# A change to a kernel

A Trainium2 kernel in raw Bass. Each change is traced through the code before it is run; then its result is given, and at the end why.

## The inputs

From the reference program:

~~~python
D_MODEL = 1024
BATCH = 1
SEQ = 256
DEPTH = 2
N_EVEN = (DEPTH + 1) // 2
N_ODD = DEPTH // 2
N_SUB = 3
RMS_EPS = 1e-6
FFN_RES = 0.5
D_FF = ((8 * D_MODEL // 3 + 127) // 128) * 128
POOL_WINDOWS = (2, 4, 8, 16)
POOL_GROUPS = len(POOL_WINDOWS)
POOL_DIM = D_MODEL // 2
POOL_GROUP_DIM = POOL_DIM // POOL_GROUPS
D_SSM = D_MODEL
SSD_HEADDIM = 64
SSD_HEADS = D_SSM // SSD_HEADDIM
SSD_GROUPS = 2
D_STATE = 128
CONV_K = 4
CONV_DIM = D_SSM + 2 * SSD_GROUPS * D_STATE
SSD_CHUNK = 128
IN_AB = POOL_DIM + D_SSM + CONV_DIM + SSD_HEADS
OUT_AB = POOL_DIM + D_SSM
MLA_HEADS = 16
QK_NOPE = 64
QK_ROPE = 32
V_DIM = 64
Q_LORA = 768
KV_LORA = 256
IN_MLA = Q_LORA + KV_LORA + QK_ROPE
ROPE_THETA = 10000.0
Q_BLOCK = 128
DEPTH_2 = 1
MEM_LEN = 256
HEAD_DIM = 64
N_HEADS = D_MODEL // HEAD_DIM
N_KV_GROUPS = 4
HEADS_PER_GROUP = N_HEADS // N_KV_GROUPS
CMP_BLOCK = 32
CMP_STRIDE = 16
SEL_BLOCK = 64
SEL_TOP_N = 16
WINDOW = 512
SEL_Q_CHUNK = 16
CONV_CH = D_MODEL
CONV_WIDTH = 31
def setup_inputs(seed=0):
    out = dict(first_inputs(seed))
    for name, value in second_inputs(seed + 1).items():
        if name != "x":
            out[name + "_2"] = value
    return out
def setup_inputs(seed=0):
    import zlib
    import numpy as np
    out = dict(_drawn_inputs(seed))
    spreads = {}
    factors = {'pool_scale': 6.117,
     'ssd_conv_b': 7.591,
     'ssd_d': 8.0,
     'ssd_norm_g': 4.305,
     'mla_q_norm_g': 8.0,
     'mla_kv_norm_g': 8.0,
     'norm_mix_g_2': 6.385,
     'conv_dw_b_2': 11.392,
     'conv_ln_g_2': 23.351,
     'conv_ln_b_2': 21.917,
     'cmp_pos_2': 3.568,
     'norm_x_g_2': 168.146,
     'norm_ffn_g_2': 11.502,
     'final_norm_g_2': 22.836}
    for name, (base, spread) in spreads.items():
        noise = np.random.default_rng([zlib.crc32(name.encode()), seed]).standard_normal(out[name].shape)
        drawn = base * np.exp(spread * noise) if base else spread * noise
        out[name] = __import__('jax').numpy.asarray(drawn.astype(out[name].dtype))
    for name, factor in factors.items():
        out[name] = (out[name] * factor).astype(out[name].dtype)
    return out
~~~

## The kernel

This version passes the check below. Parts that the changes do not touch are left out, as marked.

~~~python
from contextlib import ExitStack
import math
import numpy as np
import concourse.bass as bass
from concourse import mybir
F32 = mybir.dt.float32
F32R = mybir.dt.float32r
I32 = mybir.dt.int32
ALU = mybir.AluOpType
ACT = mybir.ActivationFunctionType
AX = mybir.AxisListType.X
P = 128
D = 1024
L = 256
# ... lines 15 to 17 left out
FT = FF // P
FG = FT // 2
# ... lines 20 to 23 left out
MODC = 512
N_MOD = 2 * 9 * D // MODC
HEADS = 16
N_CMP = (L - 32) // 16 + 1
COLS = [("c", 8), ("mod_b", 144), ("norm_g", 48), ("pool_scale", 4), ("conv_w", 48), ("conv_b", 12),
# ... lines 29 to 40 left out
COL, NCOL = offsets(COLS)
# ... lines 42 to 49 left out
def build(nc, a):
    n_stream = N_BLOCKS
    ctx = ExitStack()
    with ctx:
        def sb(name, shape, dt=F32):
            return ctx.enter_context(nc.sbuf_tensor(name, shape, dt))
        def sem(name):
            return ctx.enter_context(nc.semaphore(name))
# ... lines 58 to 60 left out
            def up(self, by=1):
                self.n += by
                return by
# ... lines 64 to 71 left out
        g_hi = sb("g_hi", [P, 2, L], F32R)
        g_lo = sb("g_lo", [P, 2, L], F32R)
        cols = sb("cols", [P, NCOL])
        small = sb("small", [P, NSML])
        cst = sb("cst", [P, NCST])
        modc = sb("modc", [P, 144])
        sg = sb("sg", [P, 8])
        grow = sb("grow", [P, D])
# ... lines 80 to 85 stand in the diff
        gcol = sb("gcol", [P, KT])
        AW = 16464
        arena = sb("arena", [P, AW])
        ps = [ctx.enter_context(nc.psum_tensor(f"ps{i}", [P, 512], F32)) for i in range(8)]
        gate_dram = nc.dram_tensor("gate_scratch", [6, D], F32, kind="Internal").ap()
        u_dram = nc.dram_tensor("u_scratch", [HEADS, P, 384], F32, kind="Internal").ap()
        def col(name, i=0, n=1):
            return cols[:, COL[name][0] + i:COL[name][0] + i + n]
        def cs(name, lo=0, hi=None, rows=P):
            s, e = CST[name]
            return cst[0:rows, s + lo:(e if hi is None else s + hi)]
        def sm(name, lo=0, hi=None, rows=slice(0, P)):
# ... lines 98 to 108 left out
        ident = cs("ident")
        V, A, T, G = Count("vector_steps"), Count("scalar_steps"), Count("tensor_steps"), Count("pool_steps")
# ... lines 111 to 114 left out
        mod_step = sem("mod_product_added")
        gated, gate_hi, gate_lo = sem("hidden_gated"), sem("hidden_hi_done"), sem("hidden_lo_done")
# ... lines 117 to 122 stand in the diff
        block = ctx.enter_context(nc.Block())
        E, VE, TE, GE = nc.scalar, nc.vector, nc.tensor, nc.gpsimd
        blocks = {"pe": 0, "hi": 0, "lo": 0}
# ... lines 126 to 144 left out
            def _(act):
                split_hi(act, h)
# ... lines 147 to 150 left out
                def _(dve):
                    split_lo(dve, h)
# ... lines 153 to 159 left out
                def _(dve):
                    split_lo(dve, h)
# ... lines 162 to 167 left out
        def _(sp):
# ... lines 169 to 178 left out
            def one(h):
                sp.wait_ge(lo_done, h - RING + 1)
                by_tile = BY_TILE <= h < BY_TILE + 24 or Z_BY_TILE <= h < Z_BY_TILE + 8 or LATENT <= h < LATENT + 8
                if by_tile:
                    base = BY_TILE if h >= BY_TILE else LATENT if h >= LATENT else Z_BY_TILE
                    first, tile = h - (h - base) % 8, (h - base) % 8
# ... lines 185 to 215 left out
        def _(pool):
            for dst, src in ((cols[:, :], a["cols"]), (cst[:, :], a["const"])):
                pool.dma_start(dst, src).then_inc(first_in.sem, first_in.up(16))
# ... lines 219 to 222 left out
            for dst, src in ((rowv[:, :], a["rows"][0:1, :].to_broadcast([P, 48])), (posi[:, :], a["positions"])):
                pool.dma_start(dst, src).then_inc(inputs.sem, inputs.up(16))
# ... lines 225 to 234 stand in the diff
            return c % 3 if isinstance(c, int) and c < PRE else 1
        def mod_load(act, half, c, extra=0):
            if isinstance(c, int) and c < 3:
                pass
            elif isinstance(c, int) and c <= PRE:
                act.wait_ge(mod_step, max((c - 3) * 8 + 4 * half + 4, extra))
            else:
                act.wait_ge(mod_step, c * 8 + 4 * (half - 1))
            pair = mod_pair(c)
            act.dma_start(mraw[pair][half], (a["mod_w"][c, half, :, :] if isinstance(c, int) else
                          a["mod_w"][bass.ds(c, 1), half, :, :].rearrange("a p n -> p (a n)"))
                          .rearrange("p (t n) -> p t n", t=4)).then_inc(mod_landed[pair][half], 16)
        def mod_landings(c):
# ... lines 248 to 254 stand in the diff
                if t == 0:
                    dve.wait_ge(mod_landed[mod_pair(c)][half], mod_landings(c))
# ... lines 257 to 263 stand in the diff
                    VE.scalar_tensor_tensor(out=total, in0=w, scalar=cact[:, k:k + 1], in1=total,
                                              op0=ALU.mult, op1=ALU.add).then_inc(mod_step, 1)
        def mod_turn(pe, c, first=False, place=0):
            pe.wait_ge(mod_step, c * 8 + 8)
            if not first:
                pe.wait_ge(mod_added, c)
            total = modp_first[c] if first else modp
            for j in range(4):
# ... lines 272 to 279 stand in the diff
            sums = ps[7][:, place:place + 256].rearrange("p (a b) -> p a b", b=64)[:, :, 0]
            VE.tensor_tensor(modc[:, sl], sums, cols[:, bl], ALU.add).then_inc(mod_added, 1)
        @block.scalar
        def _(act):
# ... lines 284 to 286 left out
            act.wait_ge(first_in.sem, first_in.n)
# ... lines 288 to 313 left out
        def normalize(src, dst, src_ready, landed_first=None, scale_after=0):
            pooled = {}
            halves = (slice(0, 512), slice(512, 1024))
            for q in range(QT):
# ... lines 318 to 327 left out
                def _(pool):
                    pool.wait_ge(A.sem, A.n)
                    GE.tensor_scalar(st[:, 8 + q:9 + q], st[:, 2 * q:2 * q + 1], st[:, 2 * q + 1:2 * q + 2], EPS,
                                       ALU.add, ALU.add).then_inc(G.sem, G.up())
                    pool.wait_ge(G.sem, G.n)
                    GE.tensor_tensor(st[:, 16 + q:17 + q], st[:, 8 + q:9 + q], st[:, 60:61], ALU.pow).then_inc(G.sem, G.up())
                pooled[q] = G.n
            @block.vector
            def _(dve):
                if scale_after:
                    dve.wait_ge(first_in.sem, first_in.n)
# ... lines 339 to 360 left out
        def _(act):
            split_hi(act, 2)
        @block.vector
        def _(dve):
            for c in range(2, PRE):
                mod_products(dve, c, range(KT), first=True)
            split_lo(dve, 2)
        bias_at = bias_products()
        @block.tensor
        def _(pe):
            pe.wait_ge(first_in.sem, first_in.n)
# ... lines 372 to 379 left out
        def _(dve):
            dve.wait_ge(mod_cols, PRE)
            VE.tensor_tensor(modc[:, 0:4 * PRE], ps[7][:, :].rearrange("p (a b) -> p a b", b=32)[:, :, 0], col("mod_b", 0, 4 * PRE), ALU.add).then_inc(mod_added, PRE)
        @block.scalar
        def _(act):
            for half in range(2):
# ... lines 386 to 391 stand in the diff
            def square(q, f):
                fs = slice(f * 512, (f + 1) * 512)
# ... lines 394 to 401 left out
            def root(q):
                @block.gpsimd
                def _(pool):
                    pool.wait_ge(A.sem, pooled[q])
                    GE.tensor_scalar(st[:, 8 + q:9 + q], st[:, 2 * q:2 * q + 1], st[:, 2 * q + 1:2 * q + 2], EPS,
                                       ALU.add, ALU.add).then_inc(G.sem, G.up())
                    pool.wait_ge(G.sem, G.n)
                    GE.tensor_tensor(st[:, 16 + q:17 + q], st[:, 8 + q:9 + q], st[:, 60:61], ALU.pow).then_inc(G.sem, G.up())
# ... lines 410 to 415 left out
            def _(act):
                act.wait_ge(G.sem, rooted[0])
                E.activation(rstd_diag[:, 0, :], ident, ACT.Copy, scale=st[:, 16:17]).then_inc(A.sem, A.up())
            diag_at[0] = (ready[0, 1], A.n)
            square(1, 1)
            root(1)
# ... lines 422 to 428 stand in the diff
                VE.tensor_scalar(rstd_diag[:, 1, :], ident, st[:, 17:18], None, ALU.mult).then_inc(V.sem, V.up())
# ... lines 430 to 434 left out
        def turn(src, n_kt, segs=None, scale=None, shift=None, kt0=0, dst=None, ready=None, done=False, mods_before=0, early=4,
# ... lines 436 to 448 left out
            elif segs:
# ... lines 450 to 459 left out
                def _(dve):
                    dve.wait_ge(A.sem, A.n)
                    for q in range(QT):
                        for s, (b, e) in enumerate(segs):
                            i = q * n + s
                            VE.tensor_scalar(st[:, 8 + i:9 + i], st[:, i:i + 1], 1.0 / (e - b), EPS,
                                               ALU.mult, ALU.add).then_inc(V.sem, V.up())
                @block.gpsimd
                def _(pool):
                    pool.wait_ge(V.sem, V.n)
                    GE.tensor_tensor(st[:, 16:16 + 2 * n], st[:, 8:8 + 2 * n],
                                       st[:, 60:61].to_broadcast([P, 2 * n]), ALU.pow).then_inc(G.sem, G.up())
# ... lines 472 to 487 left out
            def in_bank(kt):
                if by_tokens:
                    place = in_bank_of[kt]
                else:
                    place = 4 + kt if kt < 4 else 6 + kt % 2
                return ps[place][:, 0:L]
            in_bank_of = (4, 5, 0, 1, 6, 7, 2, 3) if early == 4 else (2, 4, 0, 1, 6, 7, 5, 3)
            def transpose_tile(kt, qs):
                @block.tensor
                def _(pe):
# ... lines 498 to 502 left out
                    if late_mod is not None and kt == 5 and qs[0] == 1:
                        pe.wait_ge(mod_added, late_mod + 1)
                    if mods_before and kt == (5 if by_tokens else 3) and qs[0] == 0:
                        pe.wait_ge(mod_added, mods_before)
# ... lines 507 to 528 left out
            def empty_tile(kt):
                bank, slot = in_bank(kt), pair_slot(kt)[:, (kt % 2) * L:(kt % 2 + 1) * L]
                if kt % 2 == 0:
                    @block.vector
                    def _(dve):
# ... lines 534 to 543 left out
                        else:
                            VE.tensor_scalar(slot, bank, scale(kt), shift(kt), ALU.mult, ALU.add).then_inc(V.sem, V.up())
# ... lines 546 to 574 left out
                def _(dve):
                    dve.wait_ge(A.sem, hi_step[kt])
                    VE.tensor_tensor(lo2, src2, hi2.bitcast(F32), ALU.subtract).then_inc(V.sem, V.up())
                kt_ready[kt0 + kt] = kt_ready[kt0 + kt + 1] = (V.n, hi_step[kt])
            if by_tokens:
                for kt in range(n_kt):
                    transpose_tile(kt, (0,))
                if late_mod is not None:
                    @block.tensor
                    def _(pe):
                        pe.wait_ge(V.sem, added[QT - 1, 1])
# ... lines 586 to 592 stand in the diff
                columns_at = columns()
            for kt in range(0, n_kt, 2):
# ... lines 595 to 612 left out
            def _(dve):
                dve.wait_ge(A.sem, A.n)
                VE.tensor_tensor(t_lo[:, kt:kt + n, :].rearrange("p a b -> p (a b)"), src,
                                   t_hi[:, kt:kt + n, :].rearrange("p a b -> p (a b)").bitcast(F32), ALU.subtract).then_inc(V.sem, V.up())
# ... lines 617 to 619 left out
        def gate_row(kind):
# ... lines 621 to 624 left out
            def _(pool):
                pool.wait_ge(mod_added, min(N_MOD, kind[0] // 4 + 2))
                pool.wait_ge(V.sem, V.n)
                GE.tensor_scalar(gcol[:, :], modc[:, kind[0]:kind[0] + 8], float(kind[1]), None, ALU.mult).then_inc(G.sem, G.up())
# ... lines 629 to 631 left out
                pool.dma_start(grow[:, :], line.to_broadcast([P, D])).then_inc(row_landed, 16)
# ... lines 633 to 803 left out
        def ffn(call, n_mod, mod0, residual, next_mod=None):
            h0 = blocks["pe"]
            assert blocks["hi"] == h0 + RING
            hb = 2 * FG * call
# ... lines 808 to 816 stand in the diff
                    pe.wait_ge(A.sem, kt_ready[k][1])
                    for j in (0, 2):
                        if k == 0:
                            pe.wait_ge(lo_done, h0 + j + 1)
                            if call > 0:
# ... lines 822 to 826 left out
                for t in range(2):
                    for which in range(2):
# ... lines 829 to 835 left out
                        for k in range(0 if which else split, KT):
                            if split and j == 0:
                                pe.wait_ge(V.sem, kt_ready[k][0])
                                pe.wait_ge(A.sem, kt_ready[k][1])
# ... lines 840 to 845 stand in the diff
                        for f, t in ((0, 0), (1, 0), (0, 1), (1, 1)) if q == 0 else ((0, 0), (0, 1), (1, 0), (1, 1)):
                            j = 4 + t
# ... lines 848 to 853 left out
                            if q == 1 and f == 1:
                                last.then_inc(used, 1)
# ... lines 856 to 864 stand in the diff
                    pe.wait_ge(lo_done, h0 + j + 1 + RING * i)
                    pe.wait_ge(gate_lo, hb + t + 1 + 2 * i)
                    for q in range(QT):
                        qs = slice(q * P, (q + 1) * P)
                        for f in range(2):
                            fs = slice(f * 512, (f + 1) * 512)
                            last = triple(ps[2 * q + f][:, :], g_hi[:, t, qs], g_lo[:, t, qs],
# ... lines 872 to 879 stand in the diff
                    if h + RING * i >= n_stream:
                        return
# ... lines 882 to 887 left out
            def lo_next(dve, i, j, static):
                h = h0 + j + RING
                if static:
# ... lines 891 to 893 left out
                    return
                s = slot(j)
# ... lines 896 to 904 stand in the diff
                    E.activation(g_hi[:, t, :], act_s[:, t, L:2 * L], ACT.Copy).then_inc(gate_hi, 1)
                    hi_next(act, i, 2 * t + 1, static)
                    if mod is not None and more:
                        mod_load(act, t, mod + 1)
                if not (static and i == FG - 1):
                    hi_next(act, i, 4, static)
                    hi_next(act, i, 5, static)
            def dve_body(dve, i, static, mod):
# ... lines 913 to 924 stand in the diff
                    dve.wait_ge(gate_hi, hb + t + 1 + 2 * i)
                    VE.tensor_tensor(g_lo[:, t, :], act_s[:, t, L:2 * L], g_hi[:, t, :].bitcast(F32),
                                     ALU.subtract).then_inc(gate_lo, 1)
# ... lines 928 to 936 stand in the diff
                        lo_next(dve, i, 2 * t + 1, static)
                late = static and i == FG - 1
# ... lines 939 to 949 stand in the diff
                        pe.wait_ge(V.sem, V0)
# ... lines 951 to 967 stand in the diff
                        with dve.Fori(lo, hi) as i:
# ... lines 969 to 974 stand in the diff
                return None
            if n_mod:
                blocks["hi"] = h0 + RING
                emit(0, 1, with_mod)
                if n_mod == FG:
                    emit(1, FG - 1, with_mod)
                    if residual is not None:
# ... lines 982 to 1003 left out
        def add_residual(kind):
            for q in range(QT):
                for f in range(2):
                    @block.vector
                    def _(dve):
# ... lines 1009 to 1016 left out
                        if kind is not None:
# ... lines 1018 to 1022 left out
                            VE.tensor_tensor(x[:, q, fs], x[:, q, fs], product[:, f, :], ALU.add).then_inc(V.sem, V.up())
                        else:
                            VE.tensor_tensor(x[:, q, fs], x[:, q, fs], ps[2 * q + f][:, :], ALU.add).then_inc(V.sem, V.up())
                        x_ready[q, f] = V.n
        def norm_x(gain, mods=None, ready=None, mods_before=0, early=4, late_mod=None, late_load=False, busy=0,
                   after_squares=None):
            if mods is not None:
                sh, sc = mods
                before = A.n
                def gain_and_scale():
                    @block.vector
                    def _(dve):
# ... lines 1035 to 1037 left out
                        dve.wait_ge(mod_added, (max(sh, sc) + 8) // 4)
                        VE.scalar_tensor_tensor(out=sg[:, :], in0=modc[:, sc:sc + 8], scalar=1.0, in1=gain(0, 8),
                                                  op0=ALU.add, op1=ALU.mult).then_inc(V.sem, V.up())
# ... lines 1041 to 1057 left out
        up = ar(6180, 4, 272)
# ... lines 1059 to 1067 left out
        narrow_product(16, ps[2], ahead=4)
        narrow_at, dt_read = A.n, [0]
        @block.gpsimd
        def _(pool):
            pool.wait_ge(T.sem, T.n)
            pool.wait_ge(used, blocks["pe"])
            GE.memset(xb[:, :, 0:3], 0.0).then_inc(G.sem, G.up())
            GE.memset(up[:, :, 0:16], 0.0).then_inc(G.sem, G.up())
        gate_row((mod_at(0, 5), 1.0))
        def step_sizes():
            at = T.n
            @block.vector
            def _(dve):
                dve.wait_ge(T.sem, at)
                for q in range(QT):
                    VE.tensor_tensor(dtr[:, q, :], ps[7][:, q * 16:(q + 1) * 16], rowv[:, 0:16], ALU.add).then_inc(V.sem, V.up())
# ... lines 1084 to 1093 left out
            def _(act):
                act.wait_ge(V.sem, V.n)
                E.activation(dte, dtu, ACT.Exp).then_inc(A.sem, A.up())
                E.activation(alog, rowv[:, 16:32], ACT.Exp).then_inc(A.sem, A.up())
            @block.vector
            def _(dve):
                dve.wait_ge(A.sem, A.n)
                VE.tensor_scalar(dtu, dte, 1.0, None, ALU.add).then_inc(V.sem, V.up())
            @block.scalar
            def _(act):
                act.wait_ge(V.sem, V.n)
                E.activation(dtv, dtu, ACT.Ln).then_inc(A.sem, A.up())
            @block.vector
            def _(dve):
                dve.wait_ge(A.sem, A.n)
                VE.tensor_tensor(dtm, dtm, dtv, ALU.add).then_inc(V.sem, V.up())
                VE.tensor_scalar(adt, dtu, -1.0, None, ALU.add).then_inc(V.sem, V.up())
# ... lines 1111 to 1155 left out
            def _(act):
                act.wait_ge(V.sem, tapped[pair])
                E.activation(xc[:, 2 * pair:2 * pair + 2, :], xc[:, 2 * pair:2 * pair + 2, :], ACT.Silu).then_inc(A.sem, A.up())
# ... lines 1159 to 1196 left out
            def _(act):
                act.wait_ge(V.sem, small_at["sums"])
                E.activation(dend, dend, ACT.Exp).then_inc(A.sem, A.up())
# ... lines 1200 to 1210 left out
            def _(act):
                act.wait_ge(T.sem, at)
                E.activation(btok[:, :, :].rearrange("p a b -> p (a b)"), ps[6][:, 0:2 * P], ACT.Copy).then_inc(A.sem, A.up())
# ... lines 1214 to 1239 left out
            def _(dve):
                dve.wait_ge(T.sem, at - 1)
                dve.wait_ge(A.sem, narrow_at)
                VE.tensor_copy(cbt, ps[7][:, :]).then_inc(V.sem, V.up())
            small_at["cb"] = V.n
            @block.scalar
            def _(act):
                act.wait_ge(T.sem, at)
                for g in range(2):
                    E.activation(state[:, g * 512:(g + 1) * 512], ps[2 + g][:, :], ACT.Copy).then_inc(A.sem, A.up())
# ... lines 1250 to 1252 left out
        for pair in range(8):
            bank = ps[4 + pair % 2]
            for half in range(2):
                h = blocks["pe"]
                blocks["pe"] += 1
                sl = h % RING
# ... lines 1259 to 1295 left out
        def _(act):
            act.dma_start(u_dram, u_keep[:, :].unsqueeze(1)
                          .to_broadcast([HEADS, P, 384])).then_inc(scratch.sem, scratch.up(16))
# ... lines 1299 to 1322 left out
        def z_half():
# ... lines 1324 to 1330 left out
            sl = h % RING
# ... lines 1332 to 1357 left out
        def place(n):
# ... lines 1359 to 1442 left out
        def gating(quad):
            bank, two = ps[4 + quad % 2], slice(2 * quad, 2 * quad + 2)
            @block.vector
            def _(dve):
                dve.wait_ge(T.sem, y_at[2 * quad + 1])
                for i in range(2):
                    t = 2 * quad + i
                    VE.scalar_tensor_tensor(out=xc[:, t, :], in0=xc[:, t, :], scalar=dcol[:, t:t + 1],
                                            in1=bank[:, i * L:(i + 1) * L], op0=ALU.mult, op1=ALU.add).then_inc(V.sem, V.up())
# ... lines 1452 to 1457 left out
            def _(act):
                act.wait_ge(V.sem, gated_at[quad])
                E.activation(zT[:, two, :], xc[:, two, :], ACT.Square).then_inc(A.sem, A.up())
# ... lines 1461 to 1513 left out
        def group_sums():
# ... lines 1515 to 1527 left out
            def _(dve):
                dve.wait_ge(T.sem, at)
                VE.tensor_scalar(wide, ps[7][:, :].rearrange("p (a b) -> p a b", b=P)[:, :, 0], 1.0 / 512, EPS, ALU.mult,
                                 ALU.add).then_inc(V.sem, V.up())
            at = V.n
            @block.gpsimd
            def _(pool):
                pool.wait_ge(V.sem, at)
                GE.tensor_tensor(root, wide, st[:, 60:61].to_broadcast([P, 4]), ALU.pow).then_inc(G.sem, G.up())
# ... lines 1537 to 1567 left out
                def _(dve):
                    dve.wait_ge(A.sem, y_hi[quad])
                    VE.tensor_tensor(t_lo[:, two, :], xc[:, two, :], t_hi[:, two, :].bitcast(F32), ALU.subtract).then_inc(V.sem, V.up())
                for k in (2 * quad, 2 * quad + 1):
                    kt_ready[k] = (V.n, y_hi[quad])
        between = [0]
        def beside():
            between[0] += 1
            if between[0] == 1:
                group_sums()
            if between[0] == 2:
                group_scale()
                mod_first(PRE + FG)
# ... lines 1581 to 1587 stand in the diff
        meanwhile.clear()
        mod_first(PRE + FG + 1, place_free=True, halves=(0,))
        add_residual((mod_at(0, 5), 1.0))
        norm_x(lambda k, n: col("norm_g", 16 + k, n), (mod_at(0, 6), mod_at(0, 7)), late_mod=PRE + FG, late_load=True, busy=4)
        ffn(1, FG, PRE + FG + 1, (mod_at(0, 8), 0.5), next_mod=PRE + 2 * FG + 1)
        norm_x(lambda k, n: col("norm_g", 24 + k, n), (mod_at(1, 0), mod_at(1, 1)), late_mod=PRE + 2 * FG, late_load=True, busy=7)
        ffn(2, N_MOD - PRE - 2 * FG - 1, PRE + 2 * FG + 1, (mod_at(1, 2), 0.5))
# ... lines 1595 to 1610 left out
        narrow_product(32, ps[2], ahead=4)
        narrow_at = A.n
        @block.vector
        def _(dve):
# ... lines 1615 to 1625 left out
            for q in range(QT):
                VE.tensor_scalar(ang[:, q, :], cs("invf"), posf[:, q:q + 1], None, ALU.mult).then_inc(V.sem, V.up())
            dve.wait_ge(V.sem, V.n)
            VE.tensor_scalar(rnd, ang, 1.0 / TWO_PI, big, ALU.mult, ALU.add).then_inc(V.sem, V.up())
            dve.wait_ge(V.sem, V.n)
            VE.tensor_scalar(rnd, rnd, -big, None, ALU.add).then_inc(V.sem, V.up())
            for c in parts:
                dve.wait_ge(V.sem, V.n)
                VE.scalar_tensor_tensor(out=ang, in0=rnd, scalar=-c, in1=ang, op0=ALU.mult, op1=ALU.add).then_inc(V.sem, V.up())
# ... lines 1635 to 1637 left out
            VE.scalar_tensor_tensor(out=rnd, in0=ang, scalar=math.pi / 2, in1=rnd, op0=ALU.add, op1=ALU.add).then_inc(V.sem, V.up())
# ... lines 1639 to 1643 left out
        def _(act):
            act.wait_ge(V.sem, angles_at)
            E.activation(sinr, ang, ACT.Sin).then_inc(A.sem, A.up())
            E.activation(cosr, rnd, ACT.Sin).then_inc(A.sem, A.up())
        turns_at = A.n
        def rope(dve, src, q, heads, out1, out2):
# ... lines 1650 to 1659 left out
            VE.tensor_tensor(out2, t[2], t[3], ALU.add).then_inc(V.sem, V.up())
# ... lines 1661 to 1679 left out
            def _(act):
                act.wait_ge(used, done)
                E.activation(squared[:, i, :], ps[4 + i][:, :], ACT.Square).then_inc(A.sem, A.up())
# ... lines 1683 to 1697 left out
        def root_of(mean, root):
            at = V.n
            @block.gpsimd
            def _(pool):
                pool.wait_ge(V.sem, at)
                GE.tensor_tensor(root, mean, st[:, 60:61].to_broadcast([P, 2]), ALU.pow).then_inc(G.sem, G.up())
            return G.n
        def root_on_all_rows(root, bank, root_at, rows):
# ... lines 1706 to 1714 left out
            def _(act):
                act.wait_ge(T.sem, at)
                E.activation(rows, bank, ACT.Copy).then_inc(A.sem, A.up())
            return A.n
        def scale_pair(i, rows, rows_at, slot):
            done = blocks["pe"]
            @block.vector
            def _(dve):
                dve.wait_ge(A.sem, rows_at)
                for t in range(2):
                    gain = col("kv_norm", t) if i == 0 else col("q_norm", 2 * i - 2 + t)
                    VE.scalar_tensor_tensor(out=latent[:, i, t * L:(t + 1) * L], in0=ps[4 + i][:, t * L:(t + 1) * L],
                                            scalar=gain, in1=rows, op0=ALU.mult, op1=ALU.mult).then_inc(V.sem, V.up())
            scaled = V.n
            @block.scalar
            def _(act):
                act.wait_ge(V.sem, scaled)
                act.wait_ge(used, tiles_used[0] if i else done)
                E.activation(t_hi[:, slot:slot + 2, :].rearrange("p a b -> p (a b)"), latent[:, i, :], ACT.Copy).then_inc(A.sem, A.up())
# ... lines 1734 to 1756 left out
        def _(dve):
            dve.wait_ge(T.sem, kv_sums)
            VE.tensor_scalar(kv_mean, sums_of(ps[1], 0), 1.0 / 256, EPS, ALU.mult, ALU.add).then_inc(V.sem, V.up())
# ... lines 1760 to 1783 left out
        def _(pe):
            pe.wait_ge(V.sem, kt_ready[8][0])
        early_sums = token_sums((1, 2), ps[4], 0)
        @block.vector
        def _(dve):
            dve.wait_ge(T.sem, early_sums)
            VE.tensor_scalar(q_early, sums_of(ps[4], 0), 1.0 / 768, EPS, ALU.mult, ALU.add).then_inc(V.sem, V.up())
# ... lines 1791 to 1863 left out
            def _(dve):
                dve.wait_ge(A.sem, kept)
                q3 = qm[:, q, :].rearrange("p (h d) -> p h d", d=96)
                rope(dve, q3[:, lo:hi, 64:96], q, hi - lo, q3[:, lo:hi, 64:80], q3[:, lo:hi, 80:96])
# ... lines 1868 to 1930 left out
            def _(act):
                act.wait_ge(T.sem, prepped[h])
                E.activation(qk[0:96, h % 2, :], ps[4][0:96, :], ACT.Copy).then_inc(A.sem, A.up())
# ... lines 1934 to 1946 left out
        def softmax(h):
            sl = act_s[:, h % 2, 0:384]
# ... lines 1949 to 1964 left out
        def turn_weights(h):
            sl = act_s[:, h % 2, 0:384]
# ... lines 1967 to 1974 left out
            def _(act):
                act.wait_ge(T.sem, turned_p[h])
                E.activation(tmp[:, h % 2, 0:384], ps[6][:, 0:384], ACT.Copy).then_inc(A.sem, A.up())
# ... lines 1978 to 2012 left out
            def _(act):
                act.wait_ge(T.sem, at)
                act.wait_ge(used, done)
                E.activation(t_hi[:, slot, :], ps[4][:, 0:L], ACT.Copy).then_inc(A.sem, A.up())
            hi_at = A.n
            @block.vector
            def _(dve):
                dve.wait_ge(A.sem, hi_at)
                VE.tensor_tensor(t_lo[:, slot, :], ps[4][:, 0:L], t_hi[:, slot, :].bitcast(F32), ALU.subtract).then_inc(V.sem, V.up())
# ... lines 2022 to 2129 left out
            def _(act):
                act.wait_ge(T.sem, position_at)
                E.activation(position_sum, ps[5][0:64, 0:128].rearrange("p (k c) -> p k c", c=64)[:, :, 59],
                             ACT.Copy).then_inc(A.sem, A.up())
# ... lines 2134 to 2152 left out
        narrow_product(48, ps[2], ahead=4)
# ... lines 2154 to 2182 left out
            def _(dve):
                dve.wait_ge(A.sem, A.n)
                VE.tensor_tensor(cin[:, pair, 30:286], bank[:, 0:L], s, ALU.mult).then_inc(V.sem, V.up())
# ... lines 2186 to 2212 left out
        def _(pool):
            pool.wait_ge(V.sem, V.n)
            pool.wait_ge(A.sem, A.n)
            GE.memset(act_s[:, :, :], 0.0).then_inc(G.sem, G.up())
# ... lines 2217 to 2282 left out
        for which in range(2):
# ... lines 2284 to 2313 left out
        def fill_half():
# ... lines 2315 to 2323 left out
            sl = h % RING
# ... lines 2325 to 2358 left out
                def _(act):
                    split_hi(act, ahead)
# ... lines 2361 to 2366 left out
                def _(dve):
                    split_lo(dve, ahead)
        @block.tensor
        def _(pe):
            keep_busy(ps[6], 7)
            pe.wait_ge(A.sem, kcmp_at[0])
# ... lines 2373 to 2408 left out
        def _(act):
            act.wait_ge(V.sem, V.n)
            E.activation(pn, pn, ACT.Exp).then_inc(A.sem, A.up())
# ... lines 2412 to 2527 left out
            def _(act):
                act.wait_ge(T.sem, turned_n[n])
                E.activation(tmp[:, n % 2, 0:3 * P], ps[4 + n % 2][:, 0:3 * P], ACT.Copy).then_inc(A.sem, A.up())
            pt_kept[n] = A.n
        def pass_values(n):
            pr, h, br = head_of(n)
            g, bank = h // 4, ps[6 + pr % 2]
            rows = slice(64 * (h % 2), 64 * (h % 2) + 64)
# ... lines 2536 to 2549 left out
            def _(act):
                act.wait_ge(T.sem, pv_done[4 * pr + 3])
                E.activation(qT[:, pr, :], ps[6 + pr % 2][:, 0:L], ACT.Copy).then_inc(A.sem, A.up())
# ... lines 2553 to 2569 left out
            def _(dve):
                dve.wait_ge(T.sem, sums_done[0])
                VE.tensor_scalar(mean, sum_bank(0)[:, 0:L], 1.0 / D, None, ALU.mult).then_inc(V.sem, V.up())
# ... lines 2573 to 2583 left out
            def _(act):
                act.wait_ge(V.sem, at)
                E.activation(by_pair(square, pr), by_pair(cv, pr), ACT.Square).then_inc(A.sem, A.up())
# ... lines 2587 to 2600 left out
            def _(dve):
                dve.wait_ge(T.sem, at)
                VE.tensor_scalar(wide, sum_bank(1)[:, 0:QT * P].rearrange("p (a b) -> p a b", b=P)[:, :, 0], 1.0 / D, EPS, ALU.mult, ALU.add).then_inc(V.sem, V.up())
# ... lines 2604 to 2606 left out
            def _(pool):
                pool.wait_ge(V.sem, at)
                GE.tensor_tensor(root, wide, st[:, 60:62], ALU.pow).then_inc(G.sem, G.up())
# ... lines 2610 to 2624 left out
            def _(dve):
                dve.wait_ge(T.sem, at)
                VE.tensor_copy(rstd, bank[:, L:2 * L]).then_inc(V.sem, V.up())
# ... lines 2628 to 2630 left out
            def _(dve):
                dve.wait_ge(V.sem, sum_read[7])
                VE.tensor_tensor(by_pair(cv, pr), by_pair(cv, pr), rstd.unsqueeze(1).to_broadcast([P, 2, L]),
                                   ALU.mult).then_inc(V.sem, V.up())
# ... lines 2635 to 2655 left out
            def _(dve):
                dve.wait_ge(A.sem, conv_hi[pr])
                VE.tensor_tensor(t_lo[:, two, :], cv[:, two, :], t_hi[:, two, :].bitcast(F32), ALU.subtract).then_inc(V.sem, V.up())
# ... lines 2659 to 2694 left out
                def _(act):
                    E.activation(by_pair(v, pr), by_pair(v, pr), ACT.Sigmoid).then_inc(A.sem, A.up())
                if v is gattn:
                    @block.vector
                    def _(dve):
                        dve.wait_ge(A.sem, A.n)
                        VE.tensor_tensor(by_pair(gattn, pr), by_pair(gattn, pr), by_pair(qT, pr), ALU.mult).then_inc(V.sem, V.up())
# ... lines 2702 to 2706 left out
        for pr in range(4):
            bank = ps[4 + pr]
            for half in range(2):
                h = blocks["pe"]
                blocks["pe"] += 1
                sl = h % RING
# ... lines 2713 to 2745 left out
                def _(dve):
                    dve.wait_ge(A.sem, y_hi[pr])
                    VE.tensor_tensor(t_lo[:, to, :], gattn[:, two, :], t_hi[:, to, :].bitcast(F32), ALU.subtract).then_inc(V.sem, V.up())
# ... lines 2749 to 2778 left out
        def _(pe):
            pe.wait_ge(later.sem, later.n)
# ... lines 2781 to 2916 left out
            def _(act):
                act.wait_ge(T.sem, x_turned[h])
                E.activation(tmp[:, h % 2, :], ps[7][:, :], ACT.Copy).then_inc(A.sem, A.up())
# ... lines 2920 to 3102 left out
    back = 255 - np.arange(512)
# ... lines 3104 to 3108 left out
def kernel(**inputs):
# ... lines 3110 to 3112 left out
    mod = i["mod_w"].reshape(2, 2, 4, P, 18, MODC).transpose(0, 4, 1, 3, 2, 5).reshape(N_MOD, 2, P, 4 * MODC)
# ... lines 3114 to 3128 left out
~~~

## The check

Each version is built for the chip and then run in the instruction-level simulator with its race detector on. The run must end, and the outputs must be finite and agree with the reference within bounds. A version can fail by a data race, a semaphore race, a deadlock, NaN or inf, wrong values, a read of memory that it has not written, or a refusal by the build. The simulator fills memory that was never written with NaN and refuses most reads of bytes that still belong to an earlier tile.

## Change 1, to the kernel above

~~~diff
--- before.py
+++ after.py
@@ -80,6 +80,8 @@
         cact = sb("cact", [P, KT])
         biasc = sb("biasc", [P, QT, 16, HEADS])
         st = sb("st", [P, 64])
+        same_lane = sb("same_lane", [P, 4, 32])
+        mod_lanes, mod_sum = sb("mod_lanes", [P, 16]), sb("mod_sum", [P, 4])
         rowv = sb("rowv", [P, 48])
         posi = sb("posi", [P, QT], I32)
         u_keep = sb("u_keep", [16, 384])
@@ -117,6 +119,8 @@
         silu_done = sem("silu_done")
         gate_stored, row_landed = sem("gate_line_stored"), sem("gate_row_landed")
         mod_cols, mod_added = sem("mod_columns"), sem("mod_added")
+        mod_swapped, mod_summed, mod_gathered = sem("mod_blocks_swapped"), sem("mod_lanes_summed"), sem("mod_lanes_gathered")
+        mod_taken = sem("mod_sum_taken")
         inputs, later, scratch, stored = Count("inputs_landed"), Count("rows_landed"), Count("scratch_stored"), Count("output_stored")
         biasld, first_in = Count("bias_landed"), Count("columns_and_constants_landed")
         small_in, x_in, onehot_in = Count("small_weights_landed"), Count("x_landed"), Count("onehots_landed")
@@ -225,10 +229,16 @@
             GE.memset(relx[32:33, :], NEG).then_inc(G.sem, G.up())
             pool.wait_ge(G.sem, G.n)
             GE.memset(st[:, 60:62], -0.5).then_inc(G.sem, G.up())
+            pool.wait_ge(first_in.sem, first_in.n)
+            lanes = [cs("ident", 32 * g, 32 * g + 32).unsqueeze(1).to_broadcast([P, 4, 32]) for g in range(4)]
+            GE.tensor_tensor(same_lane[:, :, :], lanes[0], lanes[1], ALU.add).then_inc(G.sem, G.up())
+            for g in (2, 3):
+                pool.wait_ge(G.sem, G.n)
+                GE.tensor_tensor(same_lane[:, :, :], same_lane[:, :, :], lanes[g], ALU.add).then_inc(G.sem, G.up())
             pool.wait_ge(mod_landed[1][1], 16)
             pool.dma_start(small[:, :], a["small"]).then_inc(small_in.sem, small_in.up(16))
         PRE = 4
-        modp = ar(1616, MODC)
+        modp, mod_swap = ar(1616, MODC), ar(2128, MODC)
         modp_first = [modp, tmp[:, 0, :], tmp[:, 1, :], act_s[:, 0, :]]
         mraw = [[ar(2128 + (2 * pair + half) * 4 * MODC, 4, MODC) for half in range(2)] for pair in range(3)]
         def mod_pair(c):
@@ -248,7 +258,7 @@
             if isinstance(c, int) and c < PRE:
                 return 16 * (c // 3 + 1)
             return c * 16 - 16 * (PRE - 2)
-        def mod_products(dve, c, ks, first=False):
+        def mod_products(dve, c, ks, turns=PRE, first=False):
             for k in ks:
                 half, t = k // 4, k % 4
                 w = mraw[mod_pair(c)][half][:, t, :]
@@ -257,7 +267,9 @@
                 total = modp_first[c] if first else modp
                 if k == 0:
                     if not first:
-                        dve.wait_ge(mod_cols, c)
+                        dve.wait_ge(mod_cols, turns)
+                        if not isinstance(c, int) or c > turns:
+                            dve.wait_ge(mod_swapped, c - turns)
                     VE.tensor_scalar(total, w, cact[:, k:k + 1], None, ALU.mult).then_inc(mod_step, 1)
                 else:
                     dve.wait_ge(mod_step, c * 8 + k)
@@ -272,8 +284,38 @@
                 at, wide = (32 * (4 * c + j), 32) if first else (place + 64 * j, 64)
                 last = TE.matmul(ps[7][:, at:at + wide], total[:, j * P:(j + 1) * P], cs("ones", 0, wide), start=True, stop=True)
             last.then_inc(mod_cols, 1)
-        def mod_add(dve, c, place=0):
-            dve.wait_ge(mod_cols, c + 1)
+        def mod_fold(dve, c, turns):
+            n = c - turns
+            dve.wait_ge(mod_step, c * 8 + 8)
+            VE.transpose(mod_swap, modp).then_inc(mod_swapped, 1)
+            dve.wait_ge(mod_swapped, n + 1)
+            if not isinstance(n, int) or n:
+                dve.wait_ge(mod_gathered, n)
+            VE.tensor_reduce(mod_lanes[:, :], mod_swap.rearrange("p (b r) -> p b r", r=32), AX, ALU.add).then_inc(mod_summed, 1)
+        def mod_gather(pe, c, turns):
+            n = c - turns
+            pe.wait_ge(mod_summed, n + 1)
+            pe.wait_ge(mod_added, c)
+            TE.matmul(ps[7][:, 0:16], same_lane[:, :, :].rearrange("p a b -> p (a b)"), mod_lanes[:, :],
+                      start=True, stop=True).then_inc(mod_gathered, 1)
+        def mod_take(act, c, turns):
+            n = c - turns
+            act.wait_ge(mod_gathered, n + 1)
+            if not isinstance(n, int) or n:
+                act.wait_ge(mod_added, c)
+            for g in range(4):
+                rows = slice(32 * g, 32 * g + 32)
+                last = E.activation(mod_sum[rows, :], ps[7][rows, g:16:4], ACT.Copy)
+            last.then_inc(mod_taken, 1)
+        def mod_place(pool, c, turns):
+            n = c - turns
+            pool.wait_ge(mod_taken, n + 1)
+            sl = slice(c * 4, c * 4 + 4) if isinstance(c, int) else bass.ds(c * 4, 4)
+            bl = slice(COL["mod_b"][0] + c * 4, COL["mod_b"][0] + c * 4 + 4) if isinstance(c, int) \
+                else bass.ds(c * 4 + COL["mod_b"][0], 4)
+            GE.tensor_tensor(modc[:, sl], mod_sum[:, :], cols[:, bl], ALU.add).then_inc(mod_added, 1)
+        def mod_add(dve, c, turns, place=0):
+            dve.wait_ge(mod_cols, turns + 1)
             sl = slice(c * 4, c * 4 + 4) if isinstance(c, int) else bass.ds(c * 4, 4)
             bl = slice(COL["mod_b"][0] + c * 4, COL["mod_b"][0] + c * 4 + 4) if isinstance(c, int) \
                 else bass.ds(c * 4 + COL["mod_b"][0], 4)
@@ -386,6 +428,7 @@
                 mod_load(act, half, PRE, extra=8 * PRE)
         rstd_diag = ar(XN - 256, QT, P)
         junk = ar(XN, 2 * QT, 512)
+        turns_at = {PRE + FG - 1: PRE, PRE + FG: PRE + 1, PRE + 2 * FG: PRE + 2}
         def squares(src, ready, late_mod=None):
             pooled, rooted, diag_at = {}, {}, {}
             start = A.n
@@ -422,7 +465,7 @@
             if late_mod is not None:
                 @block.vector
                 def _(dve):
-                    mod_products(dve, late_mod, (6, 7))
+                    mod_products(dve, late_mod, (6, 7), turns_at[late_mod])
             @block.vector
             def _(dve):
                 dve.wait_ge(G.sem, rooted[1])
@@ -586,7 +629,7 @@
                         mod_turn(pe, late_mod, place=L)
                     @block.vector
                     def _(dve):
-                        mod_add(dve, late_mod, place=L)
+                        mod_add(dve, late_mod, turns_at[late_mod], place=L)
                     if late_load:
                         mod_first(late_mod + 1, place_free=True, halves=(1,))
             if columns is not None:
@@ -808,9 +851,10 @@
             A0, V0 = A.n, V.n
             fresh = turned["at"] == (V.n, A.n)
             late_mod = n_mod == FG
+            turns = (PRE, PRE + 2, PRE + 3, None, None)[call]
             def slot(j):
                 return (h0 + j) % RING
-            def pe_body(pe, i, first, last_body, mod):
+            def pe_body(pe, i, first, last_body, owes):
                 split = KT // 2 if first and fresh else 0
                 for k in range(split):
                     pe.wait_ge(V.sem, kt_ready[k][0])
@@ -840,6 +884,8 @@
                             last = triple(ps[4 + t][:, which * L:(which + 1) * L], t_hi[:, k, :], t_lo[:, k, :],
                                           wh[:, k, :], wl[:, k, :], True, k == 0, k == KT - 1)
                         last.then_inc(used, 1)
+                        if owes is not None and j == 0:
+                            mod_gather(pe, owes, turns)
                 if last_body:
                     for q in range(QT):
                         qs = slice(q * P, (q + 1) * P)
@@ -856,9 +902,6 @@
                             elif t == 1:
                                 last.then_inc(T.sem, T.up())
                                 acc_step[q, f] = T.n
-                        if q == 0:
-                            if mod is not None and not late_mod and not first:
-                                mod_turn(pe, mod)
                     return
                 for t in range(2):
                     j = 4 + t
@@ -872,8 +915,6 @@
                                           w_hi[:, slot(j), fs], w_lo[:, slot(j), fs], False,
                                           first and t == 0, last_body and t == 1)
                     last.then_inc(used, 1)
-                    if t == (1 if first else 0) and mod is not None:
-                        mod_turn(pe, mod)
             def hi_next(act, i, j, static):
                 h = h0 + j + RING
                 if static:
@@ -896,9 +937,11 @@
                 dve.wait_ge(hi_done, h + 1 + RING * i)
                 VE.tensor_tensor(w_lo[:, s, :], raw[:, s, :], w_hi[:, s, :].bitcast(F32),
                                  ALU.subtract).then_inc(lo_done, 1)
-            def act_body(act, i, static, mod, more):
+            def act_body(act, i, static, mod, more, owes):
                 for t in range(2):
                     hi_next(act, i, 2 * t, static)
+                    if owes is not None and t == 0:
+                        mod_take(act, owes, turns)
                     act.wait_ge(used, h0 + 2 * t + 2 + RING * i)
                     E.activation(act_s[:, t, 0:L], ps[4 + t][:, 0:L], ACT.Silu).then_inc(silu_done, 1)
                     act.wait_ge(gated, hb + t + 1 + 2 * i)
@@ -913,12 +956,11 @@
                 opening = static and i == 0
                 for t in range(2):
                     if mod is not None and not opening:
-                        mod_products(dve, mod, range(4 * t, 4 * t + 2))
+                        mod_products(dve, mod, range(4 * t, 4 * t + 2), turns)
                     if not (opening and t == 1):
                         lo_next(dve, i, 2 * t, static)
-                    gate_first = t == 1 and static and i == FG - 1
-                    if mod is not None and not gate_first and not opening:
-                        mod_products(dve, mod, range(4 * t + 2, 4 * t + 4))
+                    if mod is not None and t == 0 and not opening:
+                        mod_products(dve, mod, range(4 * t + 2, 4 * t + 4), turns)
                     dve.wait_ge(silu_done, hb + t + 1 + 2 * i)
                     VE.tensor_tensor(act_s[:, t, L:2 * L], ps[4 + t][:, L:2 * L], act_s[:, t, 0:L],
                                      ALU.mult).then_inc(gated, 1)
@@ -928,9 +970,9 @@
                     if opening and t == 1:
                         lo_next(dve, i, 2, static)
                     if mod is not None and opening:
-                        mod_products(dve, mod, range(4 * t, 4 * t + 4))
-                    if mod is not None and gate_first and not late_mod:
-                        mod_products(dve, mod, range(4 * t + 2, 4 * t + 4))
+                        mod_products(dve, mod, range(4 * t, 4 * t + 4), turns)
+                    if mod is not None and t == 1 and not opening and not (late_mod and static and i == FG - 1):
+                        mod_products(dve, mod, range(4 * t + 2, 4 * t + 4), turns)
                     if t == 1 and static and i == FG - 1 and residual is not None:
                         lo_owed.append(h0 + 3 + RING * (i + 1))
                     else:
@@ -939,11 +981,14 @@
                 if not late:
                     lo_next(dve, i, 4, static)
                 if mod is not None and not (late and late_mod):
-                    mod_add(dve, mod)
+                    mod_fold(dve, mod, turns)
                 if not late:
                     lo_next(dve, i, 5, static)
+            def owed_of(i):
+                return i + mod0 - 1
             def emit(lo, hi, mod_of):
                 loop = hi - lo > 1
+                owing = 0 < lo and n_mod and lo <= n_mod
                 @block.tensor
                 def _(pe):
                     if lo == 0 and not fresh:
@@ -951,17 +996,17 @@
                         pe.wait_ge(A.sem, A0)
                     if loop:
                         with pe.Fori(lo, hi) as i:
-                            pe_body(pe, i, False, False, mod_of(i))
+                            pe_body(pe, i, False, False, owed_of(i) if owing else None)
                     else:
-                        pe_body(pe, lo, lo == 0, lo == FG - 1, mod_of(lo))
+                        pe_body(pe, lo, lo == 0, lo == FG - 1, owed_of(lo) if owing else None)
                 @block.scalar
                 def _(act):
                     if loop:
                         with act.Fori(lo, hi) as i:
-                            act_body(act, i, False, mod_of(i), True)
+                            act_body(act, i, False, mod_of(i), True, owed_of(i) if owing else None)
                     else:
                         m = mod_of(lo)
-                        act_body(act, lo, True, m, m is not None and lo + 1 < n_mod)
+                        act_body(act, lo, True, m, m is not None and lo + 1 < n_mod, owed_of(lo) if owing else None)
                 @block.vector
                 def _(dve):
                     if loop:
@@ -969,6 +1014,14 @@
                             dve_body(dve, i, False, mod_of(i))
                     else:
                         dve_body(dve, lo, True, mod_of(lo))
+                if owing:
+                    @block.gpsimd
+                    def _(pool):
+                        if loop:
+                            with pool.Fori(lo, hi) as i:
+                                mod_place(pool, owed_of(i), turns)
+                        else:
+                            mod_place(pool, owed_of(lo), turns)
             def with_mod(i):
                 return i + mod0
             def no_mod(i):
@@ -1581,7 +1634,7 @@
             if between[0] in (7, 8, 9):
                 @block.vector
                 def _(dve):
-                    mod_products(dve, PRE + FG, range(2 * between[0] - 14, 2 * between[0] - 12))
+                    mod_products(dve, PRE + FG, range(2 * between[0] - 14, 2 * between[0] - 12), turns_at[PRE + FG])
         turned["at"] = (V.n, A.n)
         meanwhile.append(beside)
         rows_product(12, D, kind=(mod_at(0, 5), 1.0), put_off=True, tile_of=lambda k: 8 + k if k < 4 else k - 4)
~~~

### Trace

1. Hunks in order.
- Buffers: `same_lane` [128,4,32], `mod_lanes` [128,16] and `mod_sum` [128,4], about 592 bytes a partition.
- Semaphores: `mod_swapped`, `mod_summed`, `mod_gathered`, `mod_taken`.
- Pool prologue: builds `same_lane` from `ident`.
- `mod_swap = ar(2128, MODC)`: arena columns 2128 to 2640.
- `mod_products` takes `turns`; its k=0 waits change.
- `mod_fold` (DVE), `mod_gather` (PE, `ps[7][:, 0:16]`), `mod_take` (ACT), `mod_place` (Pool); `mod_add` takes `turns`.
- `turns_at` is defined and used in `squares`, `turn` and `beside`.
- `ffn`: `turns` by call, gather after tile j=0, both `mod_turn` calls removed, take in `act_body`, products 6 and 7 after the gate, fold in place of add, `owed_of` and `owing`, and a Pool loop.

2. Constants. D_FF is 22*128, so FG = 11; N_MOD = 36; PRE = 4. Chunks 0 to 3 come first. The later calls give ffn 1 chunks 16 to 26 and ffn 2 n_mod = 9, chunks 27 to 35. With `turns_at` naming 14 as late, call 0 holds 4 to 14. Chunk 15 is done beside the mixer.

3. Do the `turns` numbers count `mod_cols`? It is raised PRE = 4 times first, then by `mod_turn` of 14 (5), 15 (6) and 26 (7). Before 14 it is 4, before 15 it is 5, before 16 to 26 it is 6, before 27 it is 7. The table (4, 6, 7) and `turns_at` {14:4, 15:5, 26:6} match. Folds before a chunk must equal c - turns: chunk 4 gives 0; 14 gives 10 (4 to 13); 15 gives 10; 16 gives 10; 26 gives 20; 27 gives 20; 35 gives 28. All agree.

4. Is the arithmetic right? The 32x32 block transpose gives `mod_swap[32a+r, 32b+s] = modp[32a+s, 32b+r]`. The reduction over s leaves `mod_lanes[32a+r, b]`, the sum over one partition block of column 32b+r. `same_lane[k, m]` is 1 where k and m agree modulo 32, so the matmul gives row m, column b the full sum of column 32b + m%32. Row 32g+r wants column 128j+32g+r, that is b = 4j+g, and `ps[7][rows, g:16:4]` takes g, g+4, g+8, g+12. Correct, bias added once by Pool.

5. Operands. PE writes PSUM; ACT reads PSUM at partitions 0, 32, 64 and 96; Pool touches SBUF only, since `mod_sum` carries the value out of PSUM. The vector transpose and reduction work in SBUF, the reduction along the free dimension. The Trainium skill does not say which argument order the builder's `tensor_reduce` wants.

6. Does PE read `same_lane` before Pool is done? Gather waits only on `mod_summed` and `mod_added`. `squares` makes DVE wait `G.sem` at `rooted[1]`, a count later than the `same_lane` increments, and DVE then raises `mod_summed`. The order carries over provided norm code like this precedes ffn 0; `normalize` likewise drives `G.sem` roots, though its DVE waits are partly left out. The ident load is covered by `pool.wait_ge(first_in.sem, first_in.n)`, and each in-place add waits `G.n`.

7. Does `mod_swap` overlap live data? It lies on `mraw[0][0]` (2128 to 4176). `mod_pair` gives pair 0 only to chunks 0 and 3; chunks from 4 on use pair 1 (6224 to 10320). DVE read chunk 3 long before the first fold, and no later load aims at pair 0. Other arena tenants of 2128 to 2640 during an ffn are in left-out lines.

8. `modp` reuse. First products of chunk 5 wait `mod_swapped` 1; chunk 14 waits 10. `mod_fold` waits `mod_step` c*8+8 before reading `modp`. The reduction waits `mod_swapped` n+1 for its input, and `mod_gathered` n before overwriting `mod_lanes`. Chunk 4 skips the latter, correctly.

9. The handoff per trip, call 0. Trip 0 folds chunk 4. Trip 1 owes 1+4-1 = 4: PE waits `mod_summed` 1 and `mod_added` 4; ACT waits `mod_gathered` 1; Pool waits `mod_taken` 1 and raises `mod_added` to 5. Trip 5 owes 8: `mod_added` 8 holds after 7 was placed. Trip 10 owes 13, and late chunk 14 goes through `mod_turn`, which waits `mod_added` 14. In call 2, a trip with lo = 9 owes 35 under `lo <= n_mod`, and lo = 10 owes nothing. The emit lines for that call are left out; FG-1 = 10 leaves room only for a single trip 9.

10. Can this cycle? PE in trip i waits the fold of trip i-1. That fold waits the gather of trip i-1, issued after its first tile. DVE needs nothing from PE's trip i to reach it. ACT's take comes after `hi_next(0)` and needs the gather after tile 0; PE's gather does not need that take, only the previous one through `mod_added`. Products 6 and 7 now follow `gate_lo`; ACT's half-1 load waits mod_step c*8 after its `gate_hi`, which DVE has already been given, so DVE proceeds.

11. Pool now also produces `mod_added`. Could a Pool wait precede its own producer? `gate_row` waits kind//4+2: with eight columns a kind, residual (0,8) needs 18, and (1,2) needs 24. In ffn the residual branch of a full call stands after `emit(1, FG - 1)`, when Pool has issued places up to mod0+9: 25 for call 1. Call 2 starts at 27. The mixer's gate (0,5) needs 12, after ffn 0. No self-wait.

12. `mod_added` has increments from Pool and DVE. Are they ordered? DVE's add of 14 follows a `mod_turn` that waited 14; Pool's place of 16 follows a gather that waited 16. Each increment is chained after the last.

13. PSUM bank 7. Each gather waits `mod_added` c, implying ACT's earlier read ended through `mod_taken` and Pool. The transposes after an ffn write bank 7: ACT's last take precedes its `silu` and `gate_hi` in that trip, DVE turns `gate_hi` into `gate_lo`, and PE waits `gate_lo`. Before the ffn, PE waits `kt_ready` of all tiles, so emptying reads are over.

14. `mod_take` raises `mod_taken` only on the fourth activation, while Pool reads all of `mod_sum`. The Trainium skill describes ScalarE's queue as strict FIFO and says an engine-attached update fires on completion, so the fourth's completion stands behind the other three. ACT's rewrite waits `mod_added` c.

15. `turns_at` is rebound later by `turns_at = A.n`. Is the dictionary gone when it is indexed? All indexing is for late chunks 14, 15 and 26, in blocks emitted before that line; afterwards `late_mod` is None in the printed calls.

16. Weighing. No fault was followed to failure. The riskiest new access is Pool's read of `mod_sum` after four writes with one increment, closed by `last.then_inc(mod_taken, 1)` on a FIFO engine; next are the unseen arena tenants under `mod_swap`. The forecast is a pass, with the remaining doubt on a race there or a builder refusal.

Verdict before the run: it passes the check (chance of passing: 74 in 100).

### Result

The version passed the check. It also gave the right result on a Trainium2 chip.

## Why change 1 passed

A near version was refused by the build:

~~~text
AssertionError: matmul: the stationary operand (lhsT) lowers to [[32, 128], [0, 4], [1, 32]], which must be a [K, M] pattern with exactly one free dimension (got 3 dims including the partition dim); slice or rearrange lhsT so its free dims merge (the compiler back end: "RHS AP can only have one free dimension")
  line 982, in emit: @block.tensor
  line 989, in _: pe_body(pe, i, False, False, owed_of(i) if owing else None)
  line 880, in pe_body: mod_gather(pe, owes, turns)
  line 297, in mod_gather: TE.matmul(ps[7][:, 0:16], same_lane[:, :].unsqueeze(1).to_broadcast([P, 4, 32]), mod_lanes[:, :],
~~~

From that version to this one (the hunks that bear on the fault; 3 others are left out):

~~~diff
--- before.py
+++ after.py
@@ -81,6 +81,6 @@
         biasc = sb("biasc", [P, QT, 16, HEADS])
         st = sb("st", [P, 64])
-        same_lane = sb("same_lane", [P, 32])
-        mod_lanes = sb("mod_lanes", [P, 16])
+        same_lane = sb("same_lane", [P, 4, 32])
+        mod_lanes, mod_sum = sb("mod_lanes", [P, 16]), sb("mod_sum", [P, 4])
         rowv = sb("rowv", [P, 48])
         posi = sb("posi", [P, QT], I32)
@@ -230,8 +231,9 @@
             GE.memset(st[:, 60:62], -0.5).then_inc(G.sem, G.up())
             pool.wait_ge(first_in.sem, first_in.n)
-            GE.tensor_tensor(same_lane[:, :], cs("ident", 0, 32), cs("ident", 32, 64), ALU.add).then_inc(G.sem, G.up())
+            lanes = [cs("ident", 32 * g, 32 * g + 32).unsqueeze(1).to_broadcast([P, 4, 32]) for g in range(4)]
+            GE.tensor_tensor(same_lane[:, :, :], lanes[0], lanes[1], ALU.add).then_inc(G.sem, G.up())
             for g in (2, 3):
                 pool.wait_ge(G.sem, G.n)
-                GE.tensor_tensor(same_lane[:, :], same_lane[:, :], cs("ident", 32 * g, 32 * g + 32), ALU.add).then_inc(G.sem, G.up())
+                GE.tensor_tensor(same_lane[:, :, :], same_lane[:, :, :], lanes[g], ALU.add).then_inc(G.sem, G.up())
             pool.wait_ge(mod_landed[1][1], 16)
             pool.dma_start(small[:, :], a["small"]).then_inc(small_in.sem, small_in.up(16))
@@ -295,16 +297,22 @@
             pe.wait_ge(mod_summed, n + 1)
             pe.wait_ge(mod_added, c)
-            TE.matmul(ps[7][:, 0:16], same_lane[:, :].unsqueeze(1).to_broadcast([P, 4, 32]), mod_lanes[:, :],
+            TE.matmul(ps[7][:, 0:16], same_lane[:, :, :].rearrange("p a b -> p (a b)"), mod_lanes[:, :],
                       start=True, stop=True).then_inc(mod_gathered, 1)
+        def mod_take(act, c, turns):
+            n = c - turns
+            act.wait_ge(mod_gathered, n + 1)
+            if not isinstance(n, int) or n:
+                act.wait_ge(mod_added, c)
+            for g in range(4):
+                rows = slice(32 * g, 32 * g + 32)
+                last = E.activation(mod_sum[rows, :], ps[7][rows, g:16:4], ACT.Copy)
+            last.then_inc(mod_taken, 1)
         def mod_place(pool, c, turns):
             n = c - turns
-            pool.wait_ge(mod_gathered, n + 1)
+            pool.wait_ge(mod_taken, n + 1)
             sl = slice(c * 4, c * 4 + 4) if isinstance(c, int) else bass.ds(c * 4, 4)
             bl = slice(COL["mod_b"][0] + c * 4, COL["mod_b"][0] + c * 4 + 4) if isinstance(c, int) \
                 else bass.ds(c * 4 + COL["mod_b"][0], 4)
-            for g in range(4):
-                rows = slice(32 * g, 32 * g + 32)
-                last = GE.tensor_tensor(modc[rows, sl], ps[7][rows, g:16:4], cols[rows, bl], ALU.add)
-            last.then_inc(mod_added, 1)
+            GE.tensor_tensor(modc[:, sl], mod_sum[:, :], cols[:, bl], ALU.add).then_inc(mod_added, 1)
         def mod_add(dve, c, turns, place=0):
             dve.wait_ge(mod_cols, turns + 1)
~~~

It could most easily have broken at the stationary operand of `mod_gather`. The near version kept `same_lane` as [P, 32] and passed `same_lane[:, :].unsqueeze(1).to_broadcast([P, 4, 32])` to the matmul. The message names that pattern: `[[32, 128], [0, 4], [1, 32]]`. The step of 0 cannot merge with the inner run of 32, so two free dimensions remain, and the rule, which comes from the message, allows exactly one.

The passing version stores the four copies in `sb("same_lane", [P, 4, 32])`. Its rows are 128 contiguous elements, so `same_lane[:, :, :].rearrange("p a b -> p (a b)")` lowers to one free dimension. The repeat now sits only in `lanes`, as inputs to Pool additions, which the build accepted.

The near version held a second fault that its message does not reach: `mod_place` gave Pool `ps[7][rows, g:16:4]`. The Trainium skill's PSUM page says GpSimd cannot touch PSUM and that the compiler back end's verifier refuses such an operand, so a refusal there is likely, but not run. Now `mod_take` copies those columns on ScalarE into `mod_sum`, and Pool reads `mod_sum[:, :]` from SBUF.

The arithmetic holds too: partition 32g+r takes columns g, g+4, g+8 and g+12.

The trace in hindsight. The forecast was right. Step 5 decided half of it: "Pool touches SBUF only" closes the near version's PSUM read. No step looks at the free dimensions of the matmul's lhsT, the point of the message; step 4 checks only its values. Step 11's "25" holds as a `mod_added` count; the last chunk placed by then is 24. The other recounted numbers hold: 592 bytes, 22 tiles, 36 chunks, and folds 0, 10, 10, 10, 20, 20, 28. Steps 6, 7, 9 and 11 lean on left-out lines. Step 14 infers completion order from a strict FIFO queue, more than the page states. Step 15 assumes that block bodies run when they are declared. The pass settles the arena doubt of step 7 and the `tensor_reduce` order of step 5 for this version.

To carry over. When a change adds a matmul whose stationary operand is a broadcast or rearranged view, lower it to steps and counts and check that its free dimensions merge into one. For each operand moved to Pool, check that it lies outside PSUM.
